# Gated linear attention and causal convolution GLU branch with output projection

A Trainium2 kernel in Tile, and a series of changes to it. Each change is traced through the code, then its result is given.

`emit` loads nine token blocks, normalises the first with `stats_first` and the others with `stats_x`, and `turn_x` transposes them through PSUM into `xT` as a rounded F32R part and a remainder. `v_part`, `v_block` and `project` multiply these by weights split the same way; `hgrn` computes chunk scores in the bank `ptps` and copies them under a mask into `pts`, while `conv` and `ln_main` work on the convolution branch held in `cv`. `program` emits a fast form first and a slower form under `tc.If(slow > 0)`. All eight PSUM banks are shared by four tags ("mm" 4, "aux" 2, "ops" 1, "ptps" 1), and SBUF tags rotate in the same way. Tracked data dependences order the engines, and `seq` and `after` add scheduling edges within one engine.

## The inputs

The reference program's inputs, by name, type and shape:

~~~text
x_prompt: float32 [1, 1024, 1024]
x_sample: float32 [8, 4, 1024]
state_hgrn: float32 [1, 8, 4, 128, 128]
state_conv: float32 [1, 8, 30, 512]
norm_in_g: float32 [1, 1024]
w_in: float32 [1, 1024, 3584]
lb_logits: float32 [2, 512]
hgrn_norm_g: float32 [1, 128]
b_glu: float32 [1, 1024]
conv_w: float32 [1, 31, 512]
conv_b: float32 [1, 512]
ln_g: float32 [1, 512]
ln_b: float32 [1, 512]
w_out: float32 [1, 1024, 1024]
final_norm_g: float32 [1024]
~~~

## The kernel

This version passes the check below. Parts that the changes do not touch are left out, as marked.

~~~python
import math
from contextlib import ExitStack
from functools import partial
import concourse.bass as bass
import concourse.tile as tile
from concourse import mybir
from concourse.masks import make_identity
F32 = mybir.dt.float32
BF16 = mybir.dt.bfloat16
F32R = mybir.dt.float32r
U8 = mybir.dt.uint8
I32 = mybir.dt.int32
AF = mybir.ActivationFunctionType
ALU = mybir.AluOpType
AX = mybir.AxisListType
P = 128
D = 1024
SEQ = 1024
NB = 8
NS = 4
ST = NB * NS
TOK = SEQ + ST
MB = 352
KO = 8
H = 4
CW = 31
PAD = CW - 1
UW = PAD + SEQ
UEND = UW + NB * (PAD + NS)
EPS = 1e-6
LB_MIN = 0.02
RANGE = 60.0
VPOS = 4
LEAD = 10.0
HU = 3
NWARM = 3
LHP = 2000
HP = 3000
BQ, BF, BI, BZA, BGA, BGB, BZB = 0, 4, 8, 12, 16, 20, 24
C_HG = 0
C_BGLU = 1
C_CW = 9
C_CB = C_CW + 4 * CW
C_LNG = C_CB + 4
C_LNB = C_LNG + 4
C_LOG = C_LNB + 4
C_END = C_LOG + 8
LEVELS = (64, 32, 16, 8, 4, 2, 1)
NMASK = 2 + len(LEVELS)
class Clock:
    def __init__(self, eng, cost):
        self.eng, self.cost, self.ns = eng, cost, 0.0
    def __getattr__(self, name):
        f = getattr(self.eng, name)
        def g(*a, **k):
            self.ns += self.cost(name, a, k)
            return f(*a, **k)
        return g
def _free(ap):
    n = 1
    for d in ap.shape[1:]:
        n *= d
    return n
def _dve_ns(name, a, k):
    n = _free(a[0])
    return 90 + n / 0.96 * (2 if "scan" in name else 1)
def _pe_ns(name, a, k):
    rhs = k.get("rhs")
    n = _free(a[0])
    if rhs is None:
        return 109
    return max(107, n / 2.4) if rhs.dtype == F32R else max(60, 4 * n / 2.4)
def emit(nc, tc, h, fast, flag_out=None):
    HW = 5
    with ExitStack() as ctx:
        pool = ctx.enter_context(tc.tile_pool(name="sb%d" % fast, bufs=1))
        psp = ctx.enter_context(
            tc.tile_pool(name="ps%d" % fast, bufs=1, space=bass.MemoryType.PSUM)
        )
        def sb(shape, tag, bufs=1, dt=F32):
            return pool.tile(shape, dt, tag=tag, name=tag, bufs=bufs)
        def big(dt=F32, w=TOK):
            return pool.tile([P, 4, w], dt, tag="big", name="big", bufs=6)
        def bank(tag, bufs):
            return psp.tile([P, 512], F32, tag=tag, name=tag, bufs=bufs)
        def mmbank():
            return bank("mm", 4)
        def aux():
            return bank("aux", 2)
        S = nc.scalar
        V, T = Clock(nc.vector, _dve_ns), Clock(nc.tensor, _pe_ns)
        ident = sb([P, P], "ident")
        make_identity(nc, ident)
        eps = sb([P, 1], "eps")
        nc.vector.memset(eps, EPS)
        avgr = sb([P, P], "avg", dt=F32R)
        avg = avgr.bitcast(F32)
        av = sb([P, P], "st", 5)
        nc.vector.memset(av, 1.0 / P)
        nc.vector.tensor_copy(avgr, av)
        ones = sb([33, P], "cq", 2)
        nc.vector.memset(ones, 1.0)
        xT = [[big(F32R) for _ in range(2)] for _ in range(2)]
        wih = big(F32R, D).rearrange("p a (b n) -> p (a b) n", n=512)
        gin = sb([P, D], "u", 2)
        cv = big()
        vt = sb([P, 8, 512], "vt")
        vs = sb([P, P], "vs")
        xsT = sb([P, KO, ST], "ho", 2)
        X = {"raw": 1, "u": 2, "wh": 2, "qkg": 5}
        XTAG = ("raw", "u", "wh", "wh", "raw", "qkg", "u", "wh", "qkg")
        def load_x(tb):
            n = P if tb < 8 else ST
            xr = cv[:, tb - 4, 0:D] if 4 <= tb < 8 else sb([P, D], XTAG[tb], X[XTAG[tb]])
            src = h["xp"][tb * P : (tb + 1) * P, :] if tb < 8 else h["xs"]
            nc.sync.dma_start(xr[0:n, :], src)
            return xr, n
        def after(ins, prev):
            tc.add_manual_dep(
                getattr(ins, "ins", ins),
                getattr(prev, "ins", prev).name,
                mybir.DependencyInfo(mybir.DependencyClass.NoSync, mybir.DependencyReason.DATA),
                reason="order of one engine",
            )
        prev = {}
        def seq(eng, ins):
            if eng in prev:
                after(ins, prev[eng])
            prev[eng] = ins
        def stats_x(xr, n, gps=None):
            sq = sb([P, 1], "ss", 4)
            junk = sb([P, D], "hw", HW, BF16)
            seq("A", S.activation(junk[0:n, :], xr[0:n, :], AF.Square, accum_out=sq[0:n, :]))
            seq("A", S.activation(sq[0:n, :], sq[0:n, :], AF.Ln, bias=eps[0:n, :], scale=1.0 / D))
            seq("A", S.activation(sq[0:n, :], sq[0:n, :], AF.Exp, scale=-0.5))
            if gps is None:
                parts = ((slice(0, D), gin),)
            else:
                parts = ((slice(0, 512), gps[0]), (slice(512, D), gps[1]))
            for cs, g in parts:
                seq(
                    "V",
                    V.scalar_tensor_tensor(
                        xr[0:n, cs], xr[0:n, cs], sq[0:n, :], g[0:n, :], ALU.mult, ALU.mult
                    ),
                )
        def turn_x(tb, xr, n):
            for hf in range(2):
                tp = aux() if hf else mmbank()
                for k in range(4):
                    ko = hf * 4 + k
                    ins = T.transpose(
                        tp[:, k * n : (k + 1) * n],
                        xr[0:n, ko * P : (ko + 1) * P],
                        ident[0:n, 0:n],
                    )
                    if tb < 3:
                        seq("P", ins)
                src = tp[:, 0 : 4 * n].rearrange("p (k t) -> p k t", t=n)
                hi = xT[0][hf][:, :, tb * P : tb * P + n]
                seq("A", S.copy(hi, src))
                if tb == 8:
                    seq("A", S.copy(xsT[:, 4 * hf : 4 * hf + 4, :], src))
                seq(
                    "V",
                    V.tensor_tensor(
                        xT[1][hf][:, :, tb * P : tb * P + n], src, hi.bitcast(F32), ALU.subtract
                    ),
                )
        def v_block(tb):
            ps = bank(("ops", "ptps")[tb % 2], 1)
            i = 0
            for ko in range(KO):
                for a, b in ((0, 0), (0, 1), (1, 0)):
                    T.matmul(
                        ps,
                        lhsT=xT[a][ko // 4][:, ko % 4, tb * P : (tb + 1) * P],
                        rhs=wih[:, ko, :] if b == 0 else wil[ko // 2][:, ko % 2, :],
                        start=(i == 0),
                        stop=(i == 23),
                    )
                    i += 1
            S.copy(vt[:, tb, :], ps)
        def col_tiles(ps, n, first, last, lhsT, w):
            for j in range(4):
                T.matmul(
                    ps[j * ST : (j + 1) * ST, 0:n],
                    lhsT=lhsT,
                    rhs=w(j),
                    start=first,
                    stop=last,
                    tile_position=(0, j * ST),
                )
        warm = mmbank()
        for _ in range(NWARM):
            seq("P", T.matmul(warm[:, 0:P], lhsT=avg, rhs=avg, start=True, stop=True))
        x0 = sb([P, D], XTAG[0], X[XTAG[0]])
        xs = {0: (x0, P)}
        nc.scalar.dma_start(vt[0:33:32, 0, :], h["gin"].rearrange("(a n) -> a n", a=2))
        for hf in range(2):
            hs = slice(hf * 512, hf * 512 + 512)
            nc.sync.dma_start(x0[:, hs], h["xp"][0:P, hs])
        S.preload_act_table_set("natural_log_exp_and_others")
        gps = [mmbank() for _ in range(2)]
        for hf in range(2):
            r = slice(32 * hf, 32 * hf + 1)
            seq(
                "P",
                T.matmul(
                    gps[hf],
                    lhsT=ones[r, :],
                    rhs=vt[r, 0, :],
                    start=True,
                    stop=True,
                    tile_position=(32 * hf, 0),
                ),
            )
        for _ in range(2):
            seq("P", T.matmul(warm[:, 0:P], lhsT=avg, rhs=avg, start=True, stop=True))
        wrs = []
        for j in range(4):
            wr = sb([P, 2, 512], "wraw" if j < 2 else "wl", 2)
            nc.sync.dma_start(wr, h["wi"][:, 2 * j : 2 * j + 2, :])
            wrs.append(wr)
            if j == 0:
                xs[1] = load_x(1)
        for tb in (2, 8, 3, 4, 5, 6, 7):
            xs[tb] = load_x(tb)
        v01 = [bank("ops", 1), bank("ptps", 1)]
        def v_part(tb, j):
            for a, b in ((0, 0), (1, 0), (0, 1)):
                for k in range(2):
                    ko = 2 * j + k
                    ins = T.matmul(
                        v01[tb],
                        lhsT=xT[a][ko // 4][:, ko % 4, tb * P : (tb + 1) * P],
                        rhs=wih[:, ko, :] if b == 0 else wil[j][:, k, :],
                        start=(ko == 0 and a == b),
                        stop=(ko == KO - 1 and b == 1),
                    )
                    seq("P", ins)
        wil = [sb([P, 2, 512], "qkg", 5, F32R) for _ in range(4)]
        def wi_hi(j):
            dst = wih[:, 2 * j : 2 * j + 2, :]
            seq("A", S.copy(dst, wrs[j]))
        def wi_lo(j):
            dst = wih[:, 2 * j : 2 * j + 2, :]
            seq("V", V.tensor_tensor(wil[j], wrs[j], dst.bitcast(F32), ALU.subtract))
        def stats_first(xr):
            sqs = sb([P, 2], "ss2", 4)
            sq = sb([P, 1], "ss", 4)
            v0 = sb([P, 1], "ss", 4)
            junk = sb([P, D], "hw", HW, BF16)
            for hf in range(2):
                hs = slice(hf * 512, hf * 512 + 512)
                acc = sqs[:, hf : hf + 1]
                seq("A", S.activation(junk[:, hs], xr[:, hs], AF.Square, accum_out=acc))
            seq("V", V.tensor_scalar(v0, sqs[:, 0:1], 1.0 / D, EPS, ALU.mult, ALU.add))
            seq("A", S.activation(sq, sqs[:, 1:2], AF.Ln, bias=v0, scale=1.0 / D))
            seq("A", S.activation(sq, sq, AF.Exp, scale=-0.5))
            for hf in range(2):
                hs = slice(hf * 512, hf * 512 + 512)
                seq(
                    "V",
                    V.scalar_tensor_tensor(
                        xr[:, hs], xr[:, hs], sq, gps[hf], ALU.mult, ALU.mult
                    ),
                )
        def copy_gin():
            for hf in range(2):
                seq("A", S.copy(gin[:, hf * 512 : hf * 512 + 512], gps[hf]))
        stats_first(xs[0][0])
        wi_hi(0)
        wi_lo(0)
        turn_x(0, *xs[0])
        v_part(0, 0)
        wi_hi(1)
        wi_lo(1)
        stats_x(*xs[1], gps)
        v_part(0, 1)
        wi_hi(2)
        wi_hi(3)
        wi_lo(2)
        turn_x(1, *xs[1])
        copy_gin()
        wi_lo(3)
        v_part(0, 2)
        v_part(1, 0)
        v_part(1, 1)
        stats_x(*xs[2])
        v_part(1, 2)
        stats_x(*xs[8])
        turn_x(2, *xs[2])
        v_part(0, 3)
        v_part(1, 3)
        for tb in range(2):
            S.copy(vt[:, tb, :], v01[tb])
        for a, b in ((3, 8), (4, 3), (5, 4), (6, 5), (7, 6)):
            stats_x(*xs[a])
            turn_x(b, *xs[b])
        turn_x(7, *xs[7])
        vps = mmbank()
        for j in range(4):
            for k in range(2):
                ko = 2 * j + k
                col_tiles(
# ... lines 307 to 309 left out
                    ko == KO - 1,
                    xsT[:, ko, :],
                    lambda q: wrs[j][:, k, q * P : (q + 1) * P],
                )
        S.copy(vs, vps[:, 0:P])
        cols = sb([P, C_END], "cols")
        nc.sync.dma_start(cols, h["cols"])
        nmask = 1 if fast else NMASK
        masks = sb([P, nmask, P], "masks", dt=U8)
        smask = sb([P, nmask, ST], "smask", dt=U8)
        for m0 in range(0, nmask, 5):
            m1 = min(nmask, m0 + 5)
            mr = sb([P, 5, P], "raw", 1, I32)
            nc.sync.dma_start(mr[:, 0 : m1 - m0, :], h["masks"][:, m0:m1, :])
            nc.gpsimd.tensor_copy(masks[:, m0:m1, :], mr[:, 0 : m1 - m0, :])
        mr = sb([P, NMASK, ST], "raw", 1, I32)
        nc.sync.dma_start(mr[:, 0:nmask, :], h["smask"][:, 0:nmask, :])
        nc.gpsimd.tensor_copy(smask, mr[:, 0:nmask, :])
        bmask = sb([P, NB], "bmask")
        nc.sync.dma_start(bmask, h["bmask"])
        rst = sb([P, 256], "rst")
        nc.gpsimd.memset(rst, 1.0)
# ... lines 332 to 341 left out
        bones = sb([P, P], "bones")
        nc.sync.dma_start(bones, h["bones"])
        ptss = sb([P, ST], "pts")
        nc.gpsimd.memset(ptss, 0.0)
# ... lines 346 to 351 left out
        V.tensor_tensor(lt[:, 0:4], l0, l1, ALU.max)
        V.tensor_tensor(lt[:, 4:8], l0, lt[:, 0:4], ALU.subtract)
        V.tensor_tensor(lt[:, 8:12], l1, lt[:, 0:4], ALU.subtract)
        S.activation(lt[:, 4:12], lt[:, 4:12], AF.Exp)
        V.tensor_tensor(lt[:, 0:4], lt[:, 4:8], lt[:, 8:12], ALU.add)
        V.reciprocal(lt[:, 0:4], lt[:, 0:4])
        V.tensor_tensor(lb, lt[:, 4:8], lt[:, 0:4], ALU.mult)
        V.tensor_scalar(omlb, lb, -1.0, 1.0, ALU.mult, ALU.add)
        V.tensor_scalar(nomlb, lb, -1.0, None, ALU.add)
        if fast:
            rng = sb([P, H, 16], "rng")
# ... lines 363 to 368 left out
        V.tensor_tensor(
            cb2, cols[:, C_CB : C_CB + 4], cols[:, C_CB : C_CB + 4], ALU.add
        )
        def load_w(blk):
            with tc.high_priority(HP):
                wr = sb([P, KO, P], "wraw", 2)
                nc.sync.dma_start(wr, h["win"][blk])
                hi = sb([P, KO, P], "wh", 2, F32R)
                lo = sb([P, KO, P], "wl", 2, F32R)
                S.copy(hi, wr)
                V.tensor_tensor(lo, wr, hi.bitcast(F32), ALU.subtract)
            return hi, lo
        def lnexp_after(prev):
            after(S.preload_act_table_set("natural_log_exp_and_others"), prev)
        bg = []
        hq = []
        hdone = set()
        def step(q):
            while q:
                try:
                    next(q[0])
                    return
                except StopIteration:
                    q.pop(0)
        def drain(n=1):
            for _ in range(n):
                step(bg)
        def pump():
            for _ in range(HU):
                step(hq)
            while bg and V.ns < T.ns + LEAD * 1000:
                step(bg)
        def project(w, evac, ndrain, nbs=(2, 0, 1), more=()):
            pss = []
            for nb in range(3):
                ps = mmbank()
                i = 0
                for ko in range(KO):
                    for a, b in ((0, 0), (0, 1), (1, 0)):
                        T.matmul(
                            ps[:, 0:MB],
                            lhsT=w[b][:, ko, :],
                            rhs=xT[a][ko // 4][:, ko % 4, nb * MB : (nb + 1) * MB],
                            start=(i == 0),
                            stop=(i == 23),
# ... lines 414 to 418 left out
            with tc.high_priority(HP):
                last = None
                for nb in nbs:
                    for ins in evac(nb, pss[nb][:, 0:MB]):
                        if last is not None:
                            after(ins, last)
                        last = ins
                for f in more:
                    ins = f()
                    after(ins, last)
                    last = ins
                if last is not None:
                    lnexp_after(last)
            if ndrain:
                pump()
        def act_into(dst, func, bias=0.0):
            def f(nb, ps):
                return [S.activation(dst[:, nb * MB : (nb + 1) * MB], ps, func, bias=bias)]
            return f
        late = {}
        def hgrn(hd, q, k, g):
            vcols = slice(hd * P, (hd + 1) * P)
            rows = slice(hd * ST, (hd + 1) * ST)
            ptps = late["ptps"]
            st = None
            if fast:
                gc = g[:, 0:SEQ].rearrange("p (c t) -> p c t", t=P)
                r0, r1 = rng[:, hd, 0:8], rng[:, hd, 8:16]
                V.tensor_copy(r0, gc[:, :, P // 2 - 1])
                V.tensor_tensor(r1, gc[:, :, P - 1], r0, ALU.subtract)
                eg = sb([P, 9], "eg", 2)
                V.tensor_tensor(eg[:, 1:8], r0[:, 1:8], r1[:, 0:7], ALU.add)
                V.tensor_copy(eg[:, 8:9], r1[:, 7:8])
                S.activation(eg[:, 1:9], eg[:, 1:9], AF.Exp)
            for hf in range(2):
                c0 = hf * 512
                gv = g[:, c0 : c0 + 512]
                qv = q[:, c0 : c0 + 512]
                kv = k[:, c0 : c0 + 512]
                def hw():
                    return sb([P, 512], "hw", HW)
                def rel(blk, idx, src=gv, n=512, mk=hw):
                    d = mk()
                    v = src.rearrange("p (c t) -> p c t", t=blk)
                    V.tensor_tensor(
                        d.rearrange("p (c t) -> p c t", t=blk),
                        v,
                        v[:, :, idx : idx + 1].to_broadcast([P, n // blk, blk]),
                        ALU.subtract,
                    )
                    return d
                def level(hs, src=gv, n=512, mk=hw, qq=qv, kk=kv):
                    blk = 2 * hs
                    d = rel(blk, hs - 1, src, n, mk)
                    d3 = d.rearrange("p (c t) -> p c t", t=blk)
                    q3 = qq.rearrange("p (c t) -> p c t", t=blk)
                    k3 = kk.rearrange("p (c t) -> p c t", t=blk)
                    l, r = slice(0, hs), slice(hs, blk)
                    S.activation(d3[:, :, l], d3[:, :, l], AF.Exp, scale=-1.0)
                    S.activation(d3[:, :, r], d3[:, :, r], AF.Exp)
                    V.tensor_tensor(d3[:, :, l], d3[:, :, l], k3[:, :, l], ALU.mult)
                    V.tensor_tensor(d3[:, :, r], d3[:, :, r], q3[:, :, r], ALU.mult)
                    return d
                def base(blk, idx, src=gv, n=512, mk=hw, qq=qv, kk=kv):
                    d = rel(blk, idx, src, n, mk)
                    kb = mk()
                    S.activation(kb, d, AF.Exp, scale=-1.0)
                    S.activation(d, d, AF.Exp)
                    V.tensor_tensor(kb, kb, kk, ALU.mult)
                    V.tensor_tensor(d, d, qq, ALU.mult)
                    return d, kb
                def masked(dst, src, m):
                    V.copy_predicated(dst, m, src)
                if fast:
                    qb, kb = base(P, P // 2 - 1)
                    yield
                    kps = aux()
                    for c in range(4):
                        T.transpose(kps[:, c * P : (c + 1) * P], kb[:, c * P : (c + 1) * P], ident)
                    kT = sb([P, 512], "ho", 2)
                    S.copy(kT, kps)
                    for c in range(4):
                        cs = slice(c * P, (c + 1) * P)
                        c1, ce = c * P + P // 2, c * P + P
                        T.matmul(
                            ptps[0:64, cs], lhsT=kb[:, c * P : c1], rhs=qb[:, cs],
                            start=True, stop=True,
                        )
                        T.matmul(
                            ptps[64:P, c1:ce], lhsT=kb[:, c1:ce], rhs=qb[:, c1:ce],
                            start=True, stop=True, tile_position=(0, 64),
                        )
                    for pr in range(2):
                        masked(
                            pts[pr],
                            ptps[:, pr * 256 : pr * 256 + 256].rearrange("p (c t) -> p c t", t=P),
                            masks[:, 0:1, :].to_broadcast([P, 2, P]),
                        )
                    qi = hw()
                    q0 = P if hf == 0 else 0
                    V.tensor_tensor(
                        qi[:, q0:].rearrange("p (c t) -> p c t", t=P),
                        qb[:, q0:].rearrange("p (c t) -> p c t", t=P),
                        eg[:, hf * 4 + q0 // P : hf * 4 + 4].unsqueeze(2).to_broadcast(
                            [P, 4 - q0 // P, P]
                        ),
                        ALU.mult,
                    )
                    yield
                    dps = aux()
                    for c in range(4):
                        T.matmul(
                            dps[:, c * P : (c + 1) * P],
                            lhsT=kT[:, c * P : (c + 1) * P],
                            rhs=vt[:, hf * 4 + c, vcols],
                            start=True,
                            stop=True,
                        )
                    sts = []
                    for c in range(4):
                        sts.append(st)
                        ns = sb([P, P], "st", 5)
                        dp = dps[:, c * P : (c + 1) * P]
                        if st is None:
                            V.tensor_copy(ns, dp)
                        else:
                            cc = hf * 4 + c
                            V.scalar_tensor_tensor(
                                ns, st, eg[:, cc : cc + 1], dp, ALU.mult, ALU.add
                            )
                        st = ns
                else:
                    eg = sb([P, 4], "eg", 2)
                    S.activation(eg, gv.rearrange("p (c t) -> p c t", t=P)[:, :, P - 1], AF.Exp)
                    ki = hw()
                    for c in range(4):
                        S.activation(
                            ki[:, c * P : (c + 1) * P],
                            gv[:, c * P : (c + 1) * P],
                            AF.Exp,
                            bias=gv[:, (c + 1) * P - 1 : (c + 1) * P],
                            scale=-1.0,
                        )
                    V.tensor_tensor(ki, ki, kv, ALU.mult)
                    kps = aux()
                    for c in range(4):
                        T.transpose(kps[:, c * P : (c + 1) * P], ki[:, c * P : (c + 1) * P], ident)
                    kT = sb([P, 512], "ho", 2)
                    S.copy(kT, kps)
                    yield
                    dps = aux()
                    for c in range(4):
                        T.matmul(
                            dps[:, c * P : (c + 1) * P],
                            lhsT=kT[:, c * P : (c + 1) * P],
                            rhs=vt[:, hf * 4 + c, vcols],
                            start=True,
                            stop=True,
                        )
                    sts = []
# ... lines 579 to 639 left out
            def sm():
                return sb([P, ST], "sm", 8)
# ... lines 642 to 762 left out
        def conv(c, u):
            y = cv[:, c, 0:SEQ]
            def tap(j):
                return cols[:, C_CW + c * CW + j : C_CW + c * CW + j + 1]
# ... lines 767 to 806 left out
            yield
            V.tensor_tensor(r[:, 1:], r[:, 1:], q1[:, 0:511], ALU.subtract)
            V.tensor_tensor(q0, q0, q1, ALU.add)
            yield
            for i in range(14, -1, -1):
# ... lines 812 to 816 left out
                yield
        def glu_evac(u, func, bias):
            us = u[:, UW:UEND].rearrange("p (b t) -> p b t", t=PAD + NS)
            def f(nb, ps):
                n = min(MB, SEQ - nb * MB)
                parts = [(u[:, PAD + nb * MB : PAD + nb * MB + n], ps[:, 0:n])]
                if n < MB:
                    parts.append((us[:, :, PAD:], ps[:, n:MB].rearrange("p (b t) -> p b t", t=NS)))
                out = []
                for dst, src in parts:
                    if func is not None:
                        out.append(S.activation(dst, src, func, bias=bias))
                    else:
                        V.scalar_tensor_tensor(dst, src, bias, dst, ALU.add, ALU.mult)
                return out
            return f
        order = []
        ORD = "gb0 ga0 gb1 ga1 f0 q0 f1 q1 gb2 ga2 f2 q2 gb3 ga3 f3 q3"
# ... lines 835 to 839 left out
        def silu_tile():
            return sb([P, TOK], "qkg", 5)
        ln_state = {"done": []}
        def mean(ps, hi, lo):
            T.matmul(ps, lhsT=avgr, rhs=hi, start=True, stop=False)
            T.matmul(ps, lhsT=avgr, rhs=lo, start=False, stop=True)
        def ln_pre():
            s = sb([P, TOK], "qkg", 5)
            V.tensor_tensor(s, cv[:, 0, :], cv[:, 1, :], ALU.add)
            V.tensor_tensor(s, s, cv[:, 2, :], ALU.add)
            ln_state["s"] = s
        zb = []
        def ln_main():
            s = ln_state["s"]
            for nb in range(3):
                cs = slice(nb * MB, (nb + 1) * MB)
                with tc.high_priority(LHP):
                    V.tensor_tensor(s[:, cs], s[:, cs], cv[:, 3, cs], ALU.add)
                    mp = bank("ptps", 1)
                    hi, lo = (sb([P, MB], "cq", 2, F32R) for _ in range(2))
                    S.activation(hi, s[:, cs], AF.Copy, scale=0.25)
                    V.scalar_tensor_tensor(
                        lo, s[:, cs], 0.25, hi.bitcast(F32), ALU.mult, ALU.subtract
                    )
                    mean(mp[:, 0:MB], hi, lo)
                    V.tensor_tensor(
                        cv[:, :, cs],
                        cv[:, :, cs],
                        mp[:, 0:MB].unsqueeze(1).to_broadcast([P, 4, MB]),
                        ALU.subtract,
                    )
                    sq = sb([P, 4, MB], "u", 2)
                    S.activation(sq, cv[:, :, cs], AF.Square, scale=0.5)
                    V.tensor_tensor(sq[:, 0:2], sq[:, 0:2], sq[:, 2:4], ALU.add)
                    V.tensor_tensor(sq[:, 0], sq[:, 0], sq[:, 1], ALU.add)
                    vp = mp
                    hi, lo = (sb([P, MB], "cq", 2, F32R) for _ in range(2))
                    S.copy(hi, sq[:, 0])
                    V.tensor_tensor(lo, sq[:, 0], hi.bitcast(F32), ALU.subtract)
                    mean(vp[:, 0:MB], hi, lo)
                    r = sq[:, 1]
                    S.activation(r, vp[:, 0:MB], AF.Ln, bias=eps)
                    S.activation(r, r, AF.Exp, scale=-0.5)
                    V.tensor_tensor(
                        cv[:, :, cs],
                        cv[:, :, cs],
                        r.unsqueeze(1).to_broadcast([P, 4, MB]),
                        ALU.mult,
# ... lines 888 to 890 left out
        def ln_silu(c, nb):
            cs = slice(nb * MB, (nb + 1) * MB)
            return S.activation(
                cv[:, c, cs],
                cv[:, c, cs],
                AF.Silu,
                bias=cols[:, C_LNB + c : C_LNB + c + 1],
                scale=cols[:, C_LNG + c : C_LNG + c + 1],
            )
        def ln_gate(nb, cs=range(4)):
            ts = slice(nb * MB, (nb + 1) * MB)
            for c in cs:
                V.tensor_tensor(cv[:, c, ts], cv[:, c, ts], zb[c][:, ts], ALU.mult)
        for i, (kind, c) in enumerate(order):
            if i == VPOS:
                t0 = T.ns
                for tb in range(2, 8):
                    v_block(tb)
                T.ns = t0
                ptps = bank("ptps", 1)
                V.memset(ptps, 0.0)
                late["ptps"] = ptps
                mixa = late["mixa"] = big()
            if i + 1 < len(order):
                ws.append(load_w(base_of[order[i + 1][0]] + order[i + 1][1]))
            w = ws.pop(0)
            nd = 1
            if kind == "gb":
                u = sb([P, 4 * MB], "u", 2)
                nc.gpsimd.memset(u[:, 0:PAD], 0.0)
                nc.sync.dma_start(
                    u[:, UW:UEND].rearrange("p (b t) -> p b t", t=PAD + NS)[:, :, 0:PAD], h["sc"][c]
                )
                cur["u"] = u
# ... lines 925 to 927 left out
            elif kind == "ga":
                u = cur["u"]
                project(w, glu_evac(u, None, cols[:, C_BGLU + c : C_BGLU + c + 1]), nd)
                nc.sync.dma_start(h["o_cp"][c], u[:, SEQ:UW])
                nc.sync.dma_start(
                    h["o_cs"][c],
                    u[:, UW:UEND].rearrange("p (b t) -> p b t", t=PAD + NS)[:, :, NS:],
# ... lines 935 to 937 left out
                    def lnp():
                        ln_pre()
                        yield
                    bg.insert(len(bg) - 1, lnp())
                    bg.append(ln_main())
            elif kind == "f":
                kt = sb([P, TOK], "qkg", 5)
                g = sb([P, TOK], "qkg", 5)
                project(w, act_into(kt, AF.Sigmoid), nd)
                S.activation(g, kt, AF.Ln, bias=lb[:, c : c + 1], scale=omlb[:, c : c + 1])
                S.activation(
                    kt, kt, AF.Identity, bias=omlb[:, c : c + 1], scale=nomlb[:, c : c + 1]
                )
                for hf in range(4):
                    gs = g[:, hf * 256 : hf * 256 + 256]
                    V.tensor_tensor_scan(gs, rst, gs, 0.0, ALU.mult, ALU.add)
                gs = g[:, SEQ:TOK]
# ... lines 955 to 960 left out
            elif kind == "za":
# ... lines 962 to 965 left out
                V.tensor_tensor(mixa[:, c, :], mixa[:, c, :], z, ALU.mult)
            else:
                z = silu_tile()
                zb.append(z)
# ... lines 970 to 1011 left out
        hi0 = pool.tile([P, 4, D], F32R, tag="vt", name="vt", bufs=1)
# ... lines 1013 to 1041 left out
        def newton(y, v):
            V.scalar_tensor_tensor(v, y, y, v, ALU.mult, ALU.mult)
            V.tensor_scalar(v, v, -0.5, 1.5, ALU.mult, ALU.add)
            V.tensor_tensor(y, y, v, ALU.mult)
        ops_s = bank("ops", 1)
        wraws = []
        def load_wo():
            ko = len(wraws)
            if ko < KO:
                tag, bufs = ("raw", 1) if ko % 3 == 2 else ("wraw", 2)
                wr = sb([P, D], tag, bufs)
                nc.sync.dma_start(wr, h["wo"][:, ko, :])
                wraws.append(wr)
        def sample_mm(ko):
            m = (mixa if ko < 4 else cv)[:, ko % 4, SEQ:TOK]
            col_tiles(
                ops_s,
                256,
                ko == 0,
                ko == KO - 1,
                m,
                lambda q: wraws[ko][:, q * 256 : (q + 1) * 256],
            )
            load_wo()
# ... lines 1066 to 1084 left out
        def split_mix(tb):
            ts = slice(tb * P, (tb + 1) * P)
            hi = sb([P, KO, P], "wh", 2, F32R)
            lo = sb([P, KO, P], "wl", 2, F32R)
            for gi, m in enumerate((mixa, cv)):
                hv = hi[:, 4 * gi : 4 * gi + 4, :]
                S.copy(hv, m[:, :, ts])
                V.tensor_tensor(
                    lo[:, 4 * gi : 4 * gi + 4, :], m[:, :, ts], hv.bitcast(F32), ALU.subtract
                )
            return hi, lo
# ... lines 1096 to 1162 left out
def program(nc, tc, h, fallback=True):
    with tc.tile_pool(name="flag", bufs=1) as fp:
        flag = fp.tile([1, 1], I32, name="flag")
        emit(nc, tc, h, True, flag)
        if fallback:
            slow = nc.values_load(flag[0:1, 0:1], min_val=0, max_val=1)
            with tc.If(slow > 0):
                emit(nc, tc, h, False)
def _layout(i):
# ... lines 1172 to 1174 left out
    def colv(v, n):
        return np.asarray(v).reshape(n, P).T
    def pk(m):
        return m.reshape(KO, P, -1).transpose(1, 0, 2)
# ... lines 1179 to 1188 left out
    smask = np.tile(smask, (4, 1, 1))
# ... lines 1190 to 1223 left out
_OUT = {
# ... lines 1225 to 1231 left out
def kernel(**inputs):
# ... lines 1233 to 1238 left out
    for name, a in arrays.items():
        h[name] = nc.dram_tensor(
            name, a.shape, mybir.dt.from_np(a.dtype), kind="ExternalInput"
        ).ap()
    for name, shape in _OUT.items():
        h[name] = nc.dram_tensor(name, shape, F32, kind="ExternalOutput").ap()
# ... lines 1245 to 1257 left out
~~~

## The check

Each version is built for the chip and then run in the instruction-level simulator with its race detector on. The run must end, and the outputs must be finite and agree with the reference within bounds. A version can fail by a data race (a PSUM bank conflict among them), a semaphore race, a deadlock, NaN or inf, wrong values, a read of memory that it has not written, or a refusal by the build. The simulator fills memory that was never written with NaN and refuses most reads of bytes that still belong to an earlier tile. Tile gives a tile its slot at its first write; tiles of one tag take their slots in the order in which the code first writes them, while other ready work may be reordered; a deadlock over slots is found when the kernel is built.

## Change 1, to the kernel above

~~~diff
--- before.py
+++ after.py
@@ -33,7 +33,7 @@
 VPOS = 4
 LEAD = 10.0
 HU = 3
-NWARM = 3
+NWARM = 12
 LHP = 2000
 HP = 3000
 BQ, BF, BI, BZA, BGA, BGB, BZB = 0, 4, 8, 12, 16, 20, 24
@@ -98,8 +98,6 @@
         av = sb([P, P], "st", 5)
         nc.vector.memset(av, 1.0 / P)
         nc.vector.tensor_copy(avgr, av)
-        ones = sb([33, P], "cq", 2)
-        nc.vector.memset(ones, 1.0)
         xT = [[big(F32R) for _ in range(2)] for _ in range(2)]
         wih = big(F32R, D).rearrange("p a (b n) -> p (a b) n", n=512)
         gin = sb([P, D], "u", 2)
@@ -127,23 +125,18 @@
             if eng in prev:
                 after(ins, prev[eng])
             prev[eng] = ins
-        def stats_x(xr, n, gps=None):
+        def stats_x(xr, n):
             sq = sb([P, 1], "ss", 4)
             junk = sb([P, D], "hw", HW, BF16)
             seq("A", S.activation(junk[0:n, :], xr[0:n, :], AF.Square, accum_out=sq[0:n, :]))
             seq("A", S.activation(sq[0:n, :], sq[0:n, :], AF.Ln, bias=eps[0:n, :], scale=1.0 / D))
             seq("A", S.activation(sq[0:n, :], sq[0:n, :], AF.Exp, scale=-0.5))
-            if gps is None:
-                parts = ((slice(0, D), gin),)
-            else:
-                parts = ((slice(0, 512), gps[0]), (slice(512, D), gps[1]))
-            for cs, g in parts:
-                seq(
-                    "V",
-                    V.scalar_tensor_tensor(
-                        xr[0:n, cs], xr[0:n, cs], sq[0:n, :], g[0:n, :], ALU.mult, ALU.mult
-                    ),
-                )
+            seq(
+                "V",
+                V.scalar_tensor_tensor(
+                    xr[0:n, :], xr[0:n, :], sq[0:n, :], gin[0:n, :], ALU.mult, ALU.mult
+                ),
+            )
         def turn_x(tb, xr, n):
             for hf in range(2):
                 tp = aux() if hf else mmbank()
@@ -191,32 +184,12 @@
                     stop=last,
                     tile_position=(0, j * ST),
                 )
+        S.preload_act_table_set("natural_log_exp_and_others")
         warm = mmbank()
         for _ in range(NWARM):
-            seq("P", T.matmul(warm[:, 0:P], lhsT=avg, rhs=avg, start=True, stop=True))
-        x0 = sb([P, D], XTAG[0], X[XTAG[0]])
-        xs = {0: (x0, P)}
-        nc.scalar.dma_start(vt[0:33:32, 0, :], h["gin"].rearrange("(a n) -> a n", a=2))
-        for hf in range(2):
-            hs = slice(hf * 512, hf * 512 + 512)
-            nc.sync.dma_start(x0[:, hs], h["xp"][0:P, hs])
-        S.preload_act_table_set("natural_log_exp_and_others")
-        gps = [mmbank() for _ in range(2)]
-        for hf in range(2):
-            r = slice(32 * hf, 32 * hf + 1)
-            seq(
-                "P",
-                T.matmul(
-                    gps[hf],
-                    lhsT=ones[r, :],
-                    rhs=vt[r, 0, :],
-                    start=True,
-                    stop=True,
-                    tile_position=(32 * hf, 0),
-                ),
-            )
-        for _ in range(2):
-            seq("P", T.matmul(warm[:, 0:P], lhsT=avg, rhs=avg, start=True, stop=True))
+            T.matmul(warm[:, 0:P], lhsT=avg, rhs=avg, start=True, stop=True)
+        xs = {0: load_x(0)}
+        nc.sync.dma_start(gin, h["gin"].partition_broadcast(P))
         wrs = []
         for j in range(4):
             wr = sb([P, 2, 512], "wraw" if j < 2 else "wl", 2)
@@ -242,52 +215,31 @@
         wil = [sb([P, 2, 512], "qkg", 5, F32R) for _ in range(4)]
         def wi_hi(j):
             dst = wih[:, 2 * j : 2 * j + 2, :]
-            seq("A", S.copy(dst, wrs[j]))
+            if j == 0:
+                seq("V", V.tensor_copy(dst, wrs[j]))
+            else:
+                seq("A", S.copy(dst, wrs[j]))
         def wi_lo(j):
             dst = wih[:, 2 * j : 2 * j + 2, :]
             seq("V", V.tensor_tensor(wil[j], wrs[j], dst.bitcast(F32), ALU.subtract))
-        def stats_first(xr):
-            sqs = sb([P, 2], "ss2", 4)
-            sq = sb([P, 1], "ss", 4)
-            v0 = sb([P, 1], "ss", 4)
-            junk = sb([P, D], "hw", HW, BF16)
-            for hf in range(2):
-                hs = slice(hf * 512, hf * 512 + 512)
-                acc = sqs[:, hf : hf + 1]
-                seq("A", S.activation(junk[:, hs], xr[:, hs], AF.Square, accum_out=acc))
-            seq("V", V.tensor_scalar(v0, sqs[:, 0:1], 1.0 / D, EPS, ALU.mult, ALU.add))
-            seq("A", S.activation(sq, sqs[:, 1:2], AF.Ln, bias=v0, scale=1.0 / D))
-            seq("A", S.activation(sq, sq, AF.Exp, scale=-0.5))
-            for hf in range(2):
-                hs = slice(hf * 512, hf * 512 + 512)
-                seq(
-                    "V",
-                    V.scalar_tensor_tensor(
-                        xr[:, hs], xr[:, hs], sq, gps[hf], ALU.mult, ALU.mult
-                    ),
-                )
-        def copy_gin():
-            for hf in range(2):
-                seq("A", S.copy(gin[:, hf * 512 : hf * 512 + 512], gps[hf]))
-        stats_first(xs[0][0])
+        stats_x(*xs[0])
         wi_hi(0)
+        turn_x(0, *xs[0])
         wi_lo(0)
-        turn_x(0, *xs[0])
         v_part(0, 0)
+        stats_x(*xs[1])
         wi_hi(1)
         wi_lo(1)
-        stats_x(*xs[1], gps)
+        turn_x(1, *xs[1])
         v_part(0, 1)
+        v_part(1, 0)
+        v_part(1, 1)
         wi_hi(2)
         wi_hi(3)
         wi_lo(2)
-        turn_x(1, *xs[1])
-        copy_gin()
         wi_lo(3)
+        stats_x(*xs[2])
         v_part(0, 2)
-        v_part(1, 0)
-        v_part(1, 1)
-        stats_x(*xs[2])
         v_part(1, 2)
         stats_x(*xs[8])
         turn_x(2, *xs[2])
~~~

The change loads `gin` by one partition-broadcast DMA instead of building it with `ones` matmuls into `gps`, drops `stats_first` and `copy_gin`, moves `wi_hi(0)` to the vector engine, raises `NWARM` and reorders the opening. Two things are to be checked: whether the `seq` chains agree with the data dependences in the new order, and whether `gin` and the `x` tiles obtain their slots without a circular wait.

`seq` ties each instruction to the one before it on its engine with `after(ins, prev[eng])`, so every link points back in call order. The reads point back too. `turn_x(0, *xs[0])` and `wi_lo(0)` stand before `v_part(0, 0)`. `wi_hi(1)`, `wi_lo(1)` and `turn_x(1, *xs[1])` stand before `v_part(0, 1)`, `v_part(1, 0)` and `v_part(1, 1)`, and `wi_lo(2)` and `wi_lo(3)` before `v_part(0, 2)`. In chain "V", `wi_hi(0)` precedes `wi_lo(0)`. Call order therefore satisfies links and data together, so no cycle exists. The `NWARM` matmuls carry no link, and nothing reads `warm`.

Tag "u" has 2 slots: `gin` takes one and `load_x(1)` the other. `load_x(0)` takes the single "raw" slot. Blocks 2 and 3 fill the two "wh" slots, block 8 and the four `wil` tiles the five "qkg" slots, and blocks 4 to 7 lie in `cv`, one of six "big" tiles. No load waits for a slot, and the broadcast writes all 128 partitions of `gin` that `stats_x` reads.

Verdict: it passes the check.

Result: the version passed the check.

## Change 2, on top of change 1

~~~diff
--- before.py
+++ after.py
@@ -387,6 +387,7 @@
             def f(nb, ps):
                 return [S.activation(dst[:, nb * MB : (nb + 1) * MB], ps, func, bias=bias)]
             return f
+        cv = big()
         late = {}
         def hgrn(hd, q, k, g):
             vcols = slice(hd * P, (hd + 1) * P)
@@ -451,15 +452,7 @@
                     S.copy(kT, kps)
                     for c in range(4):
                         cs = slice(c * P, (c + 1) * P)
-                        c1, ce = c * P + P // 2, c * P + P
-                        T.matmul(
-                            ptps[0:64, cs], lhsT=kb[:, c * P : c1], rhs=qb[:, cs],
-                            start=True, stop=True,
-                        )
-                        T.matmul(
-                            ptps[64:P, c1:ce], lhsT=kb[:, c1:ce], rhs=qb[:, c1:ce],
-                            start=True, stop=True, tile_position=(0, 64),
-                        )
+                        T.matmul(ptps[:, cs], lhsT=kb[:, cs], rhs=qb[:, cs], start=True, stop=True)
                     for pr in range(2):
                         masked(
                             pts[pr],
~~~

The change binds `cv` to a second `big()` tile after the token loads, and replaces the two partial score matmuls per chunk with one full matmul into `ptps`. Two things are to be checked: whether the new `cv` and `mixa` can each take a released `big` slot at first write, and whether `masks` keeps every unwanted entry of `ptps` out of `pts`.

Tag "big" has 6 slots, first held by four `xT` tiles, `wih` and the old `cv`. The old `cv` carries blocks 4 to 7 and is last read by the transposes of `turn_x(7, *xs[7])`; `wih` is last read by `v_block(7)`. Neither reader touches the new `cv` or `mixa`, so each of these gets a released slot.

With G the falling running sum of log gates, `base(P, P // 2 - 1)` makes `kb` = exp(G63 − Gs)·k and `qb` = exp(Gt − G63)·q. The version it starts from writes rows 64 to 127 only in columns `c1:ce`; in the other columns the memset leaves zeros. The full matmul now multiplies s ≥ 64 with t < 64, where both exponents are positive. Gates averaging 0.45 give 64 × 0.8 = 51 and 63 × 0.8 = 50. Each factor is finite, but e^101 exceeds fp32's e^88.7.

`V.copy_predicated(dst, m, src)` takes 256 whole columns of `ptps` as operand, inf included. Where the mask is zero a chip leaves `pts` alone; the check does not allow the inf.

Verdict: it produces NaN or inf.

Result: the version produced NaN or inf.

~~~text
NonfiniteError: ptps_1019 has 23 nonfinite elements, 0.0701904296875%
~~~

## Change 3, on top of change 1

~~~diff
--- before.py
+++ after.py
@@ -142,23 +142,18 @@
                 tp = aux() if hf else mmbank()
                 for k in range(4):
                     ko = hf * 4 + k
-                    ins = T.transpose(
+                    T.transpose(
                         tp[:, k * n : (k + 1) * n],
                         xr[0:n, ko * P : (ko + 1) * P],
                         ident[0:n, 0:n],
                     )
-                    if tb < 3:
-                        seq("P", ins)
                 src = tp[:, 0 : 4 * n].rearrange("p (k t) -> p k t", t=n)
                 hi = xT[0][hf][:, :, tb * P : tb * P + n]
-                seq("A", S.copy(hi, src))
+                S.copy(hi, src)
                 if tb == 8:
-                    seq("A", S.copy(xsT[:, 4 * hf : 4 * hf + 4, :], src))
-                seq(
-                    "V",
-                    V.tensor_tensor(
-                        xT[1][hf][:, :, tb * P : tb * P + n], src, hi.bitcast(F32), ALU.subtract
-                    ),
+                    S.copy(xsT[:, 4 * hf : 4 * hf + 4, :], src)
+                V.tensor_tensor(
+                    xT[1][hf][:, :, tb * P : tb * P + n], src, hi.bitcast(F32), ALU.subtract
                 )
         def v_block(tb):
             ps = bank(("ops", "ptps")[tb % 2], 1)
~~~

The change takes the transposes, copies and subtractions of `turn_x` out of the `seq` chains, leaving their order to the scheduler. Two things are to be checked: whether the `mm` and `aux` banks still rotate without a circular wait against the chained `v_part` and `stats_x` work, and whether every read of `xT` and `xsT` is still ordered behind its write by tracked data dependences.

`turn_x` takes an `mmbank()` (4 slots) for `hf` 0 and an `aux()` (2 slots) for `hf` 1. Each `tp` is written by four transposes and read by `S.copy(hi, src)`, the subtraction and, for block 8, the copy into `xsT`; then its bank is free. The transposes wait on `xr` from `stats_x`, and these readers wait on the transposes. None waits on `v_part`, whose banks are "ops" and "ptps". Chained `stats_x`, `wi_hi` and `wi_lo` take no bank. First writes of a tag keep code order, so a bank of `turn_x` waits only on `warm`, which has no reader, or on an earlier `turn_x` call, and no circle can form.

The links were NoSync edges, which fix a scheduling order and carry no semaphore. What protects data is the tracked access. `hi.bitcast(F32)` is a view of the bytes that `S.copy(hi, src)` wrote, so the subtraction waits for that copy. Every `v_part` and `v_block` is traced after the `turn_x` of its token block, and `col_tiles` reads `xsT` after `turn_x(7, *xs[7])`, later than block 8. Each read waits for its write.

Verdict: it passes the check.

Result: the version passed the check.

## Change 4, on top of change 1

~~~diff
--- before.py
+++ after.py
@@ -824,7 +824,7 @@
                     S.activation(sq, cv[:, :, cs], AF.Square, scale=0.5)
                     V.tensor_tensor(sq[:, 0:2], sq[:, 0:2], sq[:, 2:4], ALU.add)
                     V.tensor_tensor(sq[:, 0], sq[:, 0], sq[:, 1], ALU.add)
-                    vp = mp
+                    vp = aux()
                     hi, lo = (sb([P, MB], "cq", 2, F32R) for _ in range(2))
                     S.copy(hi, sq[:, 0])
                     V.tensor_tensor(lo, sq[:, 0], hi.bitcast(F32), ALU.subtract)
@@ -856,12 +856,10 @@
         for i, (kind, c) in enumerate(order):
             if i == VPOS:
                 t0 = T.ns
-                for tb in range(2, 8):
+                for tb in range(8):
                     v_block(tb)
                 T.ns = t0
-                ptps = bank("ptps", 1)
-                V.memset(ptps, 0.0)
-                late["ptps"] = ptps
+                late["ptps"] = bank("ptps", 1)
                 mixa = late["mixa"] = big()
             if i + 1 < len(order):
                 ws.append(load_w(base_of[order[i + 1][0]] + order[i + 1][1]))
~~~

The change gives `vp` its own `aux()` bank, runs `v_block` for all eight token blocks, and hands `ptps` to `late` without the memset. Two things are to be checked: whether every element of `ptps` that `masked` reads has been written in that tile, and whether `ln_main` can obtain an `aux` bank without a circular wait against the other users of that tag.

Per chunk, `hgrn` writes `ptps[0:64, cs]` over 128 columns and `ptps[64:P, c1:ce]` over the last 64. Rows 64 to 127 of the first 64 columns get no matmul: 64 × 64 elements in each of four chunks. `masked` then passes `ptps[:, pr * 256 : pr * 256 + 256]`, all 128 rows, as the source operand. The version it starts from covered the gap with `V.memset(ptps, 0.0)`, which is gone.

Tag "ptps" has one slot, a single 2 KiB bank. `v_block` picks `("ops", "ptps")[tb % 2]`, so its call for block 7 fills all 512 columns of that bank as its own `ps`. The new `ptps` inherits the bank at its first matmul, but the gap's bytes still belong to the earlier tile.

For "aux", `vp` is last read by `S.activation(r, vp[:, 0:MB], AF.Ln, bias=eps)`, with no other `aux()` call in between, so while it holds its bank it waits for no other `aux` bank, and a circular wait is unlikely. The first `V.copy_predicated` in `hgrn` reads the inherited bytes and is refused. A chip would find finite old sums there, which a zero mask keeps out of `pts`.

Verdict: it reads memory that it has not written, or goes out of bounds.

Result: the version read memory that it had not written, or went out of bounds.

~~~text
RuntimeError: Attempt to read data for psum tensor ptps_1070 (id: 43) accessed memory that's potentially conflicting with
  - ptps_1044 (line 85, 
~~~
